# A change to a kernel

A Trainium2 kernel in Tile. Each change is traced through the code before it is run; then its result is given, and at the end why.

## The inputs

From the reference program:

~~~python
D_MODEL = 1024
BATCH = 1
SEQ = 512
DEPTH = 1
HEAD_DIM = 64
N_FOX_HEADS = 8
N_DIL_HEADS = 8
FOX_WIDTH = N_FOX_HEADS * HEAD_DIM
DIL_WIDTH = N_DIL_HEADS * HEAD_DIM
MIX_WIDTH = FOX_WIDTH + DIL_WIDTH
IN_WIDTH = 3 * FOX_WIDTH + N_FOX_HEADS + 3 * DIL_WIDTH
DILATION_PATTERNS = ((128, 1), (512, 4), (2048, 16))
Q_BLOCK = 128
RMS_EPS = 1e-6
NEG_INF = -1e30
PEER_HEADS = 8
PEER_NKEYS = 128
PEER_EXPERTS = PEER_NKEYS * PEER_NKEYS
PEER_TOPK = 16
PEER_QDIM = 256
PEER_HALF = PEER_QDIM // 2
PEER_CHUNK = 128
N_RET_HEADS = 8
RET_HEAD_DIM = D_MODEL // N_RET_HEADS
RET_WIDTH = N_RET_HEADS * RET_HEAD_DIM
RET_CHUNK = 128
ROPE_BASE = 10000.0
CONV_WIDTH = D_MODEL
CONV_GROUPS = 8
CONV_K = 3
FFN_HIDDEN = -(-8 * D_MODEL // (3 * 256)) * 256
EPS = 1e-6
N_MOD = 6
IN_SPLITS = [RET_WIDTH, RET_WIDTH, RET_WIDTH, RET_WIDTH,
             CONV_WIDTH, CONV_WIDTH, CONV_WIDTH,
             D_MODEL, D_MODEL]
IN_COLS = sum(IN_SPLITS)
_drawn_inputs = setup_inputs
def setup_inputs(seed=0):
    out = dict(first_inputs(seed))
    for name, value in second_inputs(seed + 1).items():
        if name != "x":
            out[name + "_2"] = value
    return out
def setup_inputs(seed=0):
    import zlib
    import numpy as np
    out = dict(_drawn_inputs(seed))
    spreads = {}
    factors = {'b_forget': 23.696,
     'ada_b_2': 3.128,
     'norm_mix_g_2': 8.0,
     'ret_w_out_2': 2.751,
     'norm_ffn_g_2': 64.0,
     'final_norm_g_2': 7.828}
    for name, (base, spread) in spreads.items():
        noise = np.random.default_rng([zlib.crc32(name.encode()), seed]).standard_normal(out[name].shape)
        drawn = base * np.exp(spread * noise) if base else spread * noise
        out[name] = __import__('jax').numpy.asarray(drawn.astype(out[name].dtype))
    for name, factor in factors.items():
        out[name] = (out[name] * factor).astype(out[name].dtype)
    return out
~~~

## The kernel

This version passes the check below. Parts that the changes do not touch are left out, as marked.

~~~python
from contextlib import ExitStack, contextmanager
import numpy as np
import concourse.bass as bass
import concourse.tile as tile
from concourse import mybir
from concourse._compat import with_exitstack
F32 = mybir.dt.float32
F32R = mybir.dt.float32r
BF16 = mybir.dt.bfloat16
I32 = mybir.dt.int32
U32 = mybir.dt.uint32
AF = mybir.ActivationFunctionType
OP = mybir.AluOpType
AX = mybir.AxisListType
T = 512
D = 1024
KD = 8
NTB = 4
NH = 8
HD = 64
HB = 22
NEXP = 16384
EPS = 1e-6
NEG = -1e30
LOW = -3.0e38
FP16 = mybir.dt.float16
ND = 3
GT = ND * 128
GSCALE = 2.0 ** 14
LEAD = 34
FAR = 20
NA = 5
LQ = (3,)
LU = (3,)
MT = 3
PACE = 1.0
ME = 8
MG = 1
GB = 8
VT = 3
NROW = 3
CAND = [(a, 16 // (a + 1)) for a in range(16)]
NCAND = sum(n for _, n in CAND)
def f32(ap):
    return ap.bitcast(F32)
def some(ap, s):
    return ap.rearrange("p (b t) -> p b t", t=128)[:, s]
ALL = slice(0, 4)
HALF = (slice(0, 2), slice(2, 4))
TAIL = (slice(0, 4, 3), slice(1, 3))
class Stats:
    def __init__(self, b):
        self.b = b
        self.ps = b.bank("at", "st")
        self.sum = b.tmp.tile([128, T], F32, tag="sum", bufs=1, name="sum")
        self.first = True
    def add(self, k, x, s=ALL):
        b, nc = self.b, self.b.nc
        sq = self.sum if k == 0 else b.tmp.tile([128, T], F32, tag="sq", bufs=2, name="sq")
        nc.scalar.activation(some(sq, s), some(x, s), AF.Square)
        if 0 < k < KD - 1:
            nc.vector.tensor_tensor(some(self.sum, s), some(self.sum, s), some(sq, s), OP.add)
        if k >= KD - 2:
            src = sq if k == KD - 1 else self.sum
            for tb in range(NTB)[s]:
                nc.tensor.matmul(self.ps[:, tb:tb + 1], lhsT=src[:, tb * 128:tb * 128 + 128], rhs=b.mean_w,
                                 start=self.first, stop=k == KD - 1, skip_group_check=True)
                self.first = False
    def mean(self, s=ALL):
        return self.ps[:, s]
class Builder:
    def __init__(self, ctx, tc, a, out):
        self.nc = tc.nc
        self.tc = tc
        self.a = a
        self.out = out
        ep = ctx.enter_context
        self.const = ep(tc.tile_pool(name="const", bufs=1))
        dram = ep(tc.tile_pool(name="dram", bufs=1, space=bass.MemoryType.DRAM))
        self.dr = {"negc": dram.tile([8, T], F32, name="negc_d"),
                   "gates": dram.tile([128, GT // 16, 128, 16], F32, name="gates_d"),
                   "gel": dram.tile([FAR, 128, GT], F32, name="gel_d")}
        self.big = ep(tc.tile_pool(name="big", bufs=1))
        self.w = ep(tc.tile_pool(name="w", bufs=3))
    @contextmanager
    def phase(self, name, slots, t2, banks, small=2):
        self.nt2, self.banks = t2, banks
        with ExitStack() as s:
            if slots:
                self.act = s.enter_context(self.tc.tile_pool(name="act" + name, bufs=slots, reuse_waits="tile"))
            self.tmp = s.enter_context(self.tc.tile_pool(name="tmp" + name, bufs=2, reuse_waits="tile"))
            self.small = s.enter_context(self.tc.tile_pool(name="small" + name, bufs=small, reuse_waits="tile"))
            self.psp = s.enter_context(self.tc.tile_pool(name="ps" + name, bufs=1, space=bass.MemoryType.PSUM, reuse_waits="tile"))
            yield
    def bank(self, tag, name, shape=(128, 512)):
        return self.psp.tile(list(shape), F32, tag=tag, bufs=self.banks[tag], name=name)
    def slot(self, shape, dt, name):
        return self.act.tile(shape, dt, tag="slot", name=name)
    def mm(self, name="mm"):
        return self.bank("mm", name)
    def t2(self, name, dt=F32, shape=(128, 512)):
        return self.tmp.tile(list(shape), dt, tag="t2", bufs=self.nt2, name=name)
    def wload(self, src, shape, low=None, to=None):
        nc = self.nc
        ws = self.w.tile(shape, F32, tag="ws", bufs=4, name="ws")
        nc.sync.dma_start(ws, src)
        wh, wl = to or (self.w.tile(shape, F32R, tag=n, bufs=3, name=n) for n in ("wh", "wl"))
        nc.scalar.activation(wh, ws, AF.Copy)
        (low or nc.vector).tensor_tensor(wl, ws, f32(wh), OP.subtract)
        return wh, wl
    def mm3(self, out, wh, wl, xh, xl, first, last):
        mm = self.nc.tensor.matmul
        mm(out, lhsT=wh, rhs=xh, start=first, stop=False)
        mm(out, lhsT=wh, rhs=xl, start=False, stop=False)
        mm(out, lhsT=wl, rhs=xh, start=False, stop=last)
    def proj_chunk(self, out, src, xh, xl, nk=KD, per=None, low=None):
        per = per or nk
        for k0 in range(0, nk, per):
            n = min(per, nk - k0)
            wh, wl = self.wload(src[:, k0:k0 + n, :], [128, n, 128], low)
            for k in range(n):
                self.mm3(out, wh[:, k], wl[:, k], xh[:, k0 + k], xl[:, k0 + k],
                         k0 + k == 0, k0 + k == nk - 1)
    def proj_nat(self, dst, src, xh, xl, copy, tags, tbs=range(NTB)):
        mm = self.nc.tensor.matmul
        acc = [self.bank(t, "nat") for t in tags]
        for b in range(4):
            wh, wl = self.wload(src[b], [128, 2, 512])
            for tb, o in zip(tbs, acc):
                t = slice(tb * 128, tb * 128 + 128)
                for j in range(2):
                    k = 2 * b + j
                    mm(o, lhsT=xh[:, k, t], rhs=wh[:, j], start=k == 0, stop=False)
                    mm(o, lhsT=xh[:, k, t], rhs=wl[:, j], start=False, stop=False)
                    mm(o, lhsT=xl[:, k, t], rhs=wh[:, j], start=False, stop=k == KD - 1)
            if b < 3:
                yield
        for tb, o in zip(tbs, acc):
            copy(tb, dst[:, tb], o)
        yield
    def split(self, hi, lo, src):
        self.nc.scalar.activation(hi, src, AF.Copy)
        self.nc.vector.tensor_tensor(lo, src, f32(hi), OP.subtract)
    def rsqrt(self, ms, name, eps=EPS):
        nc = self.nc
        v, w, y, t = (self.small.tile(list(ms.shape), F32, name=f"{name}{i}") for i in range(4))
        nc.vector.tensor_scalar(v, ms, float(eps), None, op0=OP.add)
        nc.vector.tensor_scalar(t.bitcast(I32), v.bitcast(I32), 1, None, op0=OP.logical_shift_right)
        nc.vector.tensor_scalar(y.bitcast(I32), t.bitcast(I32), -1.0, float(0x5F3759DF), op0=OP.mult, op1=OP.add)
        nc.vector.tensor_scalar(w, v, -0.5, None, op0=OP.mult)
        for _ in range(3):
            nc.vector.tensor_tensor(t, y, y, OP.mult)
            nc.vector.tensor_tensor(t, t, w, OP.mult)
            nc.vector.scalar_tensor_tensor(y, t, 1.5, y, op0=OP.add, op1=OP.mult)
        return y
    def spread(self, r, p=None):
        n = r.shape[1]
        if p is None:
            p = self.bank("at", "spread", (128, 4, 128))
        for i in range(n):
            self.nc.tensor.transpose(p[:, i], r[:, i:i + 1].to_broadcast([128, 128]), self.ident)
        return p[:, :n]
    def consts(self):
        nc, a, c = self.nc, self.a, self.const
        self.hT = self.big.tile([128, KD, T], F32, name="hT")
        self.xh = self.big.tile([128, KD, T], F32R, name="xh")
        self.xl = self.big.tile([128, KD, T], F32R, name="xl")
        self.xt = self.big.tile([128, D], F32, name="xt")
        self.mean_w = c.tile([128, 1], F32, name="mean_w")
        nc.vector.memset(self.mean_w, 1.0 / D)
        self.vec = c.tile([128, a["vecs"].shape[1]], F32, name="vec")
        nc.scalar.dma_start(self.vec, a["vecs"])
        self.ones1 = c.tile([128, 1], F32, name="ones1")
        nc.vector.memset(self.ones1, 1.0)
        o = self.a["vec_off"]
        self.v = {n: self.vec[:, o[n]:o[n] + w] for n, w in self.a["vec_w"].items()}
    def consts2(self):
        nc, a, c = self.nc, self.a, self.const
        self.ident = c.tile([128, 128], F32, name="ident")
        nc.sync.dma_start(self.ident, a["k_ident"])
        tri = c.tile([128, 128], F32, name="tri")
        nc.sync.dma_start(tri, a["k_tri"])
        self.bf = c.tile([8, 1], F32, name="bf")
        nc.sync.dma_start(self.bf, a["b_forget"])
        self.identb = c.tile([128, 128], BF16, name="identb")
        nc.vector.tensor_copy(self.identb, self.ident)
        self.tri = c.tile([128, 128], BF16, name="trib")
        nc.vector.tensor_copy(self.tri, tri)
    def ada(self, j):
        nc, a = self.nc, self.a
        if j == 0:
            self.cs = self.const.tile([128, KD], F32, name="cs")
            nc.scalar.activation(self.cs, self.v["c"], AF.Silu)
            self.mod = self.const.tile([128, 48], F32, name="mod")
        acc = self.tmp.tile([128, D], F32, tag="fa", bufs=2, name="ada")
        for k in range(KD):
            w = self.w.tile([128, D], F32, tag="ws", bufs=4, name="ws")
            nc.sync.dma_start(w, a["ada_w"][j, k])
            f = self.cs[:, k:k + 1]
            if k == 0:
                nc.scalar.activation(acc, w, AF.Copy, scale=f)
            elif k < NA:
                nc.vector.scalar_tensor_tensor(acc, w, f, acc, op0=OP.mult, op1=OP.add)
            else:
                nc.scalar.activation(w, w, AF.Copy, scale=f)
                nc.gpsimd.tensor_tensor(acc, acc, w, OP.add)
        p = self.bank("pt", "adaps")
        for m in range(8):
            nc.tensor.matmul(p[:, m:m + 1], lhsT=acc[:, m * 128:m * 128 + 128], rhs=self.ones1,
                             start=True, stop=True)
        nc.vector.tensor_tensor(self.mod[:, j * 8:j * 8 + 8], p[:, 0:8],
                                self.v["ada_b"][:, j * 8:j * 8 + 8], OP.add)
        if j == 5:
            self.gs = self.const.tile([128, 16], F32, name="gs")
            for i, (g, sc) in enumerate((("norm_mix_g", 1), ("norm_ffn_g", 4))):
                nc.vector.scalar_tensor_tensor(self.gs[:, i * 8:i * 8 + 8], self.mod[:, sc * 8:sc * 8 + 8], 1.0,
                                               self.v[g], op0=OP.add, op1=OP.mult)
    def norm_split(self, s, g, r, shift=None, each=None, p=None):
        nc = self.nc
        rs = self.spread(r, p)
        for k in range(KD):
            xh, xl = some(self.xh[:, k], s), some(self.xl[:, k], s)
            y = some(self.t2("y"), slice(0, r.shape[1]))
            nc.vector.scalar_tensor_tensor(y, some(self.hT[:, k], s), g[:, k:k + 1], rs, op0=OP.mult, op1=OP.mult)
            if shift is not None:
# ... lines 226 to 232 left out
            if shift is None or k % 2:
                (nc.gpsimd if k % 2 else nc.vector).tensor_tensor(xl, y, f32(xh), OP.subtract)
            if each:
                each(k, y)
    def proj_halves(self, outs, srcs, mid):
        w = [self.wload(i, [128, KD, 128], self.nc.gpsimd) for i in srcs]
        for h in range(2):
            if h:
                mid()
            t = slice(256 * h, 256 * h + 256)
            for o, (wh, wl) in zip(outs, w):
                for k in range(KD):
                    self.mm3(o[:, t], wh[:, k], wl[:, k], self.xh[:, k, t], self.xl[:, k, t], k == 0, k == KD - 1)
    def attention(self):
# ... lines 247 to 252 left out
        r = self.const.tile([128, NTB], F32, name="r1")
# ... lines 254 to 257 left out
        for b in range(4):
# ... lines 259 to 263 left out
            if b == 3:
                self.consts2()
                for k in range(KD):
                    st.add(k, self.hT[:, k])
                nc.vector.tensor_copy(r, self.rsqrt(st.mean(), "n1"))
            next(half[0])
        for _ in range(2):
            next(half[1])
        self.norm_split(ALL, g, r)
        for _ in half[1]:
            pass
        mh = self.slot([128, KD, T], F32R, "mixh")
        ml = self.slot([128, KD, T], F32R, "mixl")
        qk = self.qk(0)
        p = self.mm("fg")
        self.proj_chunk(p, a["w_in_t"][16], xh, xl)
        self.forget(p)
        for c in range(8):
            ahead = self.qk(c + 1) if c < 7 else None
            self.heads(c, *qk, v, mh, ml)
            qk = ahead
            if 1 <= c <= 6:
                self.ada(c - 1)
        self.half1 = self.const.tile([128, 2], F32, name="half1")
        def after(h, st):
            r = self.rsqrt(st.mean(HALF[h]), "n2")
            if h == 0:
                self.norm_split(HALF[0], self.v["norm2_g"], r)
            else:
                nc.vector.tensor_copy(self.half1, r)
        self.resid(a["w_out"], mh, ml, ("mm", "mm"), after)
    def qk(self, c):
        nc, a, xh, xl = self.nc, self.a, self.xh, self.xl
        kind = c // 4
        ks, qh, ql = ([self.tmp.tile([128, T], F32R, tag=f"{n}{i}", name=n) for i in range(2)]
                      for n in ("ks", "qh", "ql"))
        p = self.mm("q")
        self.proj_chunk(p, a["w_in_t"][8 * kind + c % 4], xh, xl)
        for i in range(2):
            u = p[64 * i:64 * i + 64]
            nc.gpsimd.memset(f32(ql[i][64:128]), 0.0)
            nc.scalar.activation(qh[i][0:64], u, AF.Copy, scale=HD ** -0.5)
            nc.scalar.activation(qh[i][64:128], u, AF.Copy, scale=HD ** -0.5)
            nc.vector.scalar_tensor_tensor(ql[i][0:64], u, HD ** -0.5, f32(qh[i][0:64]),
                                           op0=OP.mult, op1=OP.subtract)
        p = self.mm("k")
        self.proj_chunk(p, a["w_in_t"][8 * kind + 4 + c % 4], xh, xl)
        for i in range(2):
            u = p[64 * i:64 * i + 64]
            nc.scalar.activation(ks[i][0:64], u, AF.Copy)
            nc.vector.tensor_tensor(ks[i][64:128], u, f32(ks[i][0:64]), OP.subtract)
        return ks, qh, ql
    def heads(self, c, ks, qh, ql, v, mh, ml):
        nc, a = self.nc, self.a
        fox = c < 4
        den = self.small.tile([128, NTB, 2], F32, name="den")
        o = self.bank("o", "o", (128, NTB, 2, HD))
        bias = []
        for i in range(2):
            h = 2 * (c % 4) + i
            b = self.tmp.tile([128, T], F32, tag="bias", bufs=3, name="bias")
            if fox:
                nc.sync.dma_start(b, self.dr["negc"][h].partition_broadcast(128))
            else:
                nc.sync.dma_start(b, a["k_dil"][:, h])
            bias.append(b)
        for tb in range(NTB):
            n = 128 * (tb + 1)
            w = max(n, 256)
            t = slice(tb * 128, n)
            for i in range(2):
                s = self.bank("at", "s")
                nc.tensor.matmul(s[:, :w], lhsT=qh[i][:, t], rhs=ks[i][:, :w], start=True, stop=False)
                nc.tensor.matmul(s[:, :w], lhsT=ql[i][:, t], rhs=ks[i][:, :w], start=False, stop=not fox)
                if fox:
                    nc.tensor.matmul(s[:, t], lhsT=self.identb, rhs=self.tri, start=False, stop=True)
                b = bias[i][:, :n] if fox else bias[i][:, 512 - n:]
                e = self.tmp.tile([128, T], F32, tag="e", bufs=4, name="e")
                m = self.small.tile([128, 1], F32, tag="m", bufs=4, name="m")
                nc.vector.tensor_tensor_reduce(e[:, :n], s[:, :n], b, scale=-1.0, scalar=3.0e38,
                                               op0=OP.add, op1=OP.min, accum_out=m)
                nc.scalar.activation(e[:, :n], e[:, :n], AF.Exp, bias=m, scale=-1.0, accum_out=den[:, tb, i:i + 1])
                pt = self.bank("pt", "pt", (128, 4, 128))
                for sb in range(tb + 1):
                    nc.tensor.transpose(pt[:, sb], e[:, sb * 128:sb * 128 + 128], self.ident)
                pts = self.tmp.tile([128, 4, 128], F32, tag="pts", bufs=3, name="pts")
                if i:
                    nc.vector.tensor_copy(pts[:, :tb + 1], pt[:, :tb + 1])
                else:
                    nc.scalar.activation(pts[:, :tb + 1], pt[:, :tb + 1], AF.Copy)
                for sb in range(tb + 1):
                    nc.tensor.matmul(o[:, tb, i], lhsT=pts[:, sb],
                                     rhs=v[:, sb, (2 * c + i) * HD:(2 * c + i + 1) * HD],
                                     start=sb == 0, stop=sb == tb)
        rd = self.small.tile([128, NTB, 2], F32, name="rd")
        nc.vector.reciprocal(rd, den)
        mix = self.tmp.tile([128, NTB, 2, HD], F32, tag="mix", bufs=1, name="mix")
        nc.vector.tensor_tensor(mix, o, rd[:, :, :, None].to_broadcast([128, NTB, 2, HD]), OP.mult)
        p = self.bank("pt", "mt")
        for tb in range(NTB):
            nc.tensor.transpose(p[:, tb * 128:tb * 128 + 128], mix[:, tb].rearrange("p i d -> p (i d)"), self.ident)
        self.split(mh[:, c], ml[:, c], p)
    def resid(self, w, xh, xl, tags, after, gate=None):
        nc = self.nc
        st = Stats(self)
        def add(m, p, t, s):
            h = self.hT[:, m, t]
            if gate is None:
                nc.vector.tensor_tensor(h, p[:, t], h, OP.add)
            else:
                nc.vector.scalar_tensor_tensor(h, p[:, t], gate[:, m:m + 1], h, op0=OP.mult, op1=OP.add)
            st.add(m, self.hT[:, m], s)
        n = KD - len(tags)
        for m in range(n):
            p = self.mm("res")
            self.proj_chunk(p, w[m], xh, xl)
            add(m, p, slice(0, T), ALL)
        keep = self.slot([128, KD - n, 2, KD, 128], F32R, "wlast")
        ws = [self.wload(w[m], [128, KD, 128], to=(keep[:, m - n, 0], keep[:, m - n, 1])) for m in range(n, KD)]
        ps = [self.bank(t, "res") for t in tags]
        for h in range(2):
            t = slice(256 * h, 256 * h + 256)
            for m in range(n, KD):
                p, (wh, wl) = ps[m - n], ws[m - n]
                for k in range(KD):
                    self.mm3(p[:, t], wh[:, k], wl[:, k], xh[:, k, t], xl[:, k, t], k == 0, k == KD - 1)
                add(m, p, t, HALF[h])
            after(h, st)
    def forget(self, p):
        nc = self.nc
        f1, f2 = (self.tmp.tile([8, 2, T], F32, tag="fa", bufs=2, name="fg") for _ in range(2))
        z, m, e, u = f1[:, 0], f1[:, 1], f2[:, 0], f2[:, 1]
        nc.vector.tensor_scalar(z, p[0:8], self.bf, None, op0=OP.add)
        nc.vector.scalar_tensor_tensor(m, z, -1.0, z, op0=OP.mult, op1=OP.min)
        nc.scalar.activation(e, m, AF.Exp)
        nc.vector.tensor_scalar(u, e, 1.0, None, op0=OP.add)
        nc.vector.tensor_scalar(m, u, 1.0, None, op0=OP.subtract)
        nc.vector.tensor_tensor(e, e, m, OP.subtract)
        nc.vector.reciprocal(m, u)
        nc.vector.tensor_tensor(e, e, m, OP.mult)
        nc.scalar.activation(m, u, AF.Ln)
        nc.vector.tensor_tensor(e, e, m, OP.add)
        nc.vector.scalar_tensor_tensor(e, z, 0.0, e, op0=OP.min, op1=OP.subtract)
        nc.vector.memset(z, 1.0)
        nc.vector.tensor_tensor_scan(u, z, e, 0.0, op0=OP.mult, op1=OP.add)
        nc.vector.tensor_scalar(z, u, -1.0, None, op0=OP.mult)
        nc.scalar.dma_start(self.dr["negc"], z)
    def queries(self):
        nc, a = self.nc, self.a
        xh, xl = self.xh, self.xl
        xp = {}
        def xt(k, y):
            if k % 4 == 0:
                xp[0] = self.bank("at", "xt")
            nc.tensor.transpose(xp[0][:, k % 4 * 128:k % 4 * 128 + 128], y[:, 1], self.ident)
            if k % 4 == 3:
                nc.scalar.activation(self.xt[:, k // 4 * 512:k // 4 * 512 + 512], xp[0], AF.Copy)
        self.ef = self.big2.tile([128, NTB, 8, 16], F32, name="ef")
        self.g = self.big2.tile([128, NTB, 8, 16], F32, name="g")
        pend = None
        for c in range(16):
            if c % 4 == 0:
                tv = self.small.tile([128, 4, NTB, 16], F32, name="tv")
                ti = self.small.tile([128, 4, NTB, 16], U32, name="ti")
            if c == 0:
                ps = [self.mm("q") for _ in range(3)]
                self.proj_halves(ps, [a["wq"][i] for i in range(3)],
                                 lambda: self.norm_split(HALF[1], self.v["norm2_g"], self.half1, each=xt))
            if c < 3:
                p = ps[c]
            else:
                p = self.mm("q")
                self.proj_chunk(p, a["wq"][c], xh, xl, low=nc.vector if c % 4 in LQ else nc.gpsimd)
            q = self.t2("qc")
            nc.scalar.activation(q, p, AF.Copy)
            sk = self.tmp.tile([128, 128], F32, tag="sk", bufs=3, name="sk")
            nc.sync.dma_start(sk, a["subkeys"][c])
            s = self.bank("at", "sp", (128, 4, 128))
            for tb in range(NTB):
                nc.tensor.matmul(s[:, tb], lhsT=q[:, tb * 128:tb * 128 + 128], rhs=sk,
                                 start=True, stop=True)
            sc = self.tmp.tile([128, 4, 128], F32, tag="sc", bufs=3, name="sc")
            nc.scalar.activation(sc, s, AF.Copy)
            for tb in range(NTB):
                self.top16(sc[:, tb], tv[:, c % 4, tb], ti[:, c % 4, tb])
            self.more(nc.vector if c % 4 in LU else nc.gpsimd)
            if pend is not None:
                next(pend, None)
            if c % 4 == 3:
                pend = self.level2(c // 4, tv, ti)
        for _ in pend:
            for _ in range(MT):
                self.more(nc.gpsimd)
    def level2(self, grp, tv, ti):
        nc = self.nc
        tf = self.small.tile([128, 4, NTB, 16], F32, name="tf")
        nc.scalar.activation(tf, ti, AF.Copy)
        v = tv.rearrange("p (h q) t k -> p h q t k", q=2)
        x = tf.rearrange("p (h q) t k -> p h q t k", q=2)
        x1 = self.small.tile([128, 2, NTB, 16], F32, name="x1")
        nc.scalar.activation(x1, x[:, :, 0], AF.Copy, scale=128.0)
        cand = self.small.tile([128, 2, NTB, NCAND], F32, name="cand")
        cidx = self.small.tile([128, 2, NTB, NCAND], F32, name="cidx")
        o = 0
        for i, n in CAND:
            sh = [128, 2, NTB, n]
            nc.vector.tensor_tensor(cand[:, :, :, o:o + n], v[:, :, 1, :, 0:n],
                                    v[:, :, 0, :, i:i + 1].to_broadcast(sh), OP.add)
            nc.gpsimd.tensor_tensor(cidx[:, :, :, o:o + n], x[:, :, 1, :, 0:n],
                                    x1[:, :, :, i:i + 1].to_broadcast(sh), OP.add)
            o += n
        yield
        cv = self.small.tile([128, 2, NTB, 16], F32, name="cv")
        ci = self.small.tile([128, 2, NTB, 16], U32, name="ci")
        cf = self.small.tile([128, 2, NTB, 16], FP16, name="cf")
        for h in range(2):
            for tb in range(NTB):
                self.top16(cand[:, h, tb], cv[:, h, tb], ci[:, h, tb])
            nc.scalar.activation(cf[:, h], ci[:, h], AF.Copy)
        e = self.small.tile([128, 2, NTB, 16], F32, name="ex")
        nc.vector.tensor_tensor(e, cv, cv[:, :, :, 0:1].to_broadcast([128, 2, NTB, 16]), OP.subtract)
        nc.scalar.activation(e, e, AF.Exp)
        yield
        for h in range(2):
            for tb in range(NTB):
                oh = self.tmp.tile([128, NCAND, 16], FP16, tag="oh", bufs=3, name="oh")
                nc.vector.tensor_tensor(oh, self.iotac, cf[:, h, tb, None, :].to_broadcast([128, NCAND, 16]),
                                        OP.is_equal)
                ov = self.tmp.tile([128, NCAND, 16], F32, tag="ov", bufs=2, name="ov")
                (nc.vector if grp == 3 and tb % 2 else nc.gpsimd).tensor_tensor(ov, oh, cidx[:, h, tb, :, None].to_broadcast([128, NCAND, 16]), OP.mult)
                nc.vector.tensor_reduce(self.ef[:, tb, 2 * grp + h], ov.rearrange("p c k -> p k c"),
                                        axis=AX.X, op=OP.add)
            if h == 0:
                yield
        z = self.small.tile([128, 2, NTB], F32, name="z")
        nc.vector.tensor_reduce(z, e, axis=AX.X, op=OP.add)
        nc.vector.reciprocal(z, z)
        nc.vector.tensor_tensor(self.g[:, :, 2 * grp:2 * grp + 2].rearrange("p t h k -> p h t k"), e,
                                z[:, :, :, None].to_broadcast([128, 2, NTB, 16]), OP.mult)
    def top16(self, s, v, i):
        nc = self.nc
        n = s.shape[-1]
        nc.vector.max(v[:, 0:8], s)
        nc.vector.max_index(i[:, 0:8], v[:, 0:8], s)
        r = self.small.tile([128, 128], F32, tag="rest", bufs=2, name="rest")
        nc.vector.match_replace(r[:, :n], v[:, 0:8], s, LOW)
        nc.vector.max(v[:, 8:16], r[:, :n])
        nc.vector.max_index(i[:, 8:16], v[:, 8:16], r[:, :n])
    def gates(self):
        nc = self.nc
        eu = self.small.tile([128, NTB, 128], U32, bufs=1, name="eu")
        nc.vector.tensor_copy(eu, self.ef.rearrange("p t h k -> p t (h k)"))
        self.eidx = self.big2.tile([128, 128], U32, name="eidx")
        nc.vector.tensor_copy(self.eidx, eu[:, NTB - 1])
        self.gt = self.big2.tile([128, 128], F32, name="gt")
        nc.vector.tensor_copy(self.gt, self.g[:, NTB - 1].rearrange("p h k -> p (h k)"))
        iu = self.small.tile([128, 2, ND, 128], U32, bufs=1, name="iu")
        nc.vector.tensor_scalar(iu[:, 0], eu[:, :ND], 7, None, op0=OP.logical_shift_right)
        nc.vector.tensor_scalar(iu[:, 1], eu[:, :ND], 127, None, op0=OP.bitwise_and)
        iff = self.small.tile([128, 2, ND, 128], F32, bufs=1, name="iff")
        nc.vector.tensor_copy(iff, iu)
        iT = [self.small.tile([128, GT], FP16, bufs=1, name=f"iT{j}") for j in range(2)]
        gT = [self.small.tile([128, GT], FP16, bufs=1, name=f"gT{j}") for j in range(2)]
        for j in range(3):
            p = self.bank("at", "it")
            for tb in range(ND):
                src = iff[:, j, tb] if j < 2 else self.g[:, tb].rearrange("p h k -> p (h k)")
                nc.tensor.transpose(p[:, tb * 128:tb * 128 + 128], src, self.ident)
            if j < 2:
                nc.scalar.activation(iT[j], p[:, :GT], AF.Copy)
            else:
                nc.scalar.activation(gT[0], p[:, :GT], AF.Copy, scale=GSCALE)
                nc.vector.scalar_tensor_tensor(gT[1], p[:, :GT], GSCALE, gT[0], op0=OP.mult, op1=OP.subtract)
        for c in range(GT // 16):
            gs = self.tmp.tile([128, 128, 16], F32, tag="gs", bufs=2, name="gst")
            for q in range(2):
                t0 = 16 * c + 8 * q
                o = [self.tmp.tile([128, 128, 8], FP16, tag=f"o{j}", name=f"o{j}") for j in range(4)]
                def bc(x):
                    return x[:, None, t0:t0 + 8].to_broadcast([128, 128, 8])
                nc.vector.tensor_tensor(o[0], self.iota8, bc(iT[0]), OP.is_equal)
                nc.vector.tensor_tensor(o[1], self.iota8, bc(iT[1]), OP.is_equal)
                nc.vector.tensor_tensor(o[2], o[1], bc(gT[0]), OP.mult)
                nc.gpsimd.tensor_tensor(o[3], o[1], bc(gT[1]), OP.mult)
                for w in range(2):
                    p = self.bank("g", "gp", (128, 4, 128))
                    for t in range(4):
                        i = 4 * w + t
                        nc.tensor.matmul(p[:, t], lhsT=o[0][:, :, i], rhs=o[2][:, :, i], start=True, stop=False)
                        nc.tensor.matmul(p[:, t], lhsT=o[0][:, :, i], rhs=o[3][:, :, i], start=False, stop=True)
                    nc.scalar.activation(gs[:, :, 8 * q + 4 * w:8 * q + 4 * w + 4],
                                         p.rearrange("p t i -> p i t"), AF.Copy, scale=1.0 / GSCALE)
            nc.sync.dma_start(self.gd[:, c], gs)
            if c % MG == 0:
                self.more()
    def more(self, low=None):
        i = self.un
        if i - FAR >= min(128, self.vn + LEAD):
            return
        self.un += 1
        j = i - FAR if i >= FAR else 128 - FAR + i
        h = self.gel.tile([128, GT], F32, tag="gel", bufs=LEAD, name="gel")
        if i < 128:
            self.upart(j, h, low)
        if i < FAR:
            self.nc.sync.dma_start(self.dr["gel"][i], h)
            return
        if i >= 128:
            self.nc.sync.dma_start(h, self.dr["gel"][i - 128])
        self.hid[j] = h
    def upart(self, j, h, low):
        nc = self.nc
        wh, wl = self.wload(self.a["u_blk"][j], [128, KD, 128], low)
        p = self.pu.tile([128, GT], F32, tag="u", bufs=2, name="up")
        for k in range(KD):
            self.mm3(p, wh[:, k], wl[:, k], self.xh[:, k, :GT], self.xl[:, k, :GT], k == 0, k == KD - 1)
        nc.scalar.activation(h, p, AF.Gelu)
    def vprep(self, j, low):
        nc = self.nc
        if j % GB == 0:
            self.gr = self.tmp.tile([128, GT // 16, GB, 16], F32, tag="gr", bufs=2, name="gr")
            nc.sync.dma_start(self.gr, self.gd[:, :, j:j + GB, :])
        w = self.hid.pop(j)
        wv = w.rearrange("p (c t) -> p c t", t=16)
        nc.vector.tensor_tensor(wv, wv, self.gr[:, :, j % GB], OP.mult)
        ah = self.tmp.tile([128, GT], F32R, tag="ah", bufs=VT, name="ah")
        al = self.tmp.tile([128, GT], F32R, tag="al", bufs=VT, name="al")
        self.split(ah, al, w)
        vh, vl = self.wload(self.a["v_blk"][j], [128, D], low)
        return j, ah, al, vh, vl
    def vmul(self, tb, q, j, ah, al, vh, vl):
        mm = self.nc.tensor.matmul
        t = slice(tb * 128, tb * 128 + 128)
        d = slice(q * 512, q * 512 + 512)
        o = self.oacc[2 * tb + q]
        mm(o, lhsT=ah[:, t], rhs=vh[:, d], start=j == 0, stop=False)
        mm(o, lhsT=ah[:, t], rhs=vl[:, d], start=False, stop=False)
        mm(o, lhsT=al[:, t], rhs=vh[:, d], start=False, stop=j == 127)
    def row(self, table, j):
        u = self.tmp.tile([128, D], F32, tag="row", bufs=NROW, name="row")
        self.nc.gpsimd.indirect_dma_start(out=u, out_offset=None, in_=self.a[table],
                                          in_offset=bass.IndirectOffsetOnAxis(ap=self.eidx[:, j:j + 1], axis=0))
        return u
    def gather_step(self, i):
        nc = self.nc
        if i == 0:
            self.hg = self.small.tile([128, 128], F32, bufs=1, name="hg")
            self.wg = self.small.tile([128, 128], F32, bufs=1, name="wg")
            self.acc = self.tmp.tile([128, D], F32, tag="acc", bufs=1, name="acc")
        if i < 128:
            u = self.row("peer_u", i)
            scr = self.tmp.tile([128, D], BF16, tag="scr", bufs=1, name="scr")
            nc.vector.tensor_tensor_reduce(scr, u, self.xt, scale=1.0, scalar=0.0,
                                           op0=OP.mult, op1=OP.add, accum_out=self.hg[:, i:i + 1])
            return
        j = i - 128
        if j == 0:
            nc.scalar.activation(self.wg, self.hg, AF.Gelu)
            nc.vector.tensor_tensor(self.wg, self.wg, self.gt, OP.mult)
        u = self.row("peer_v", j)
        if j == 0:
            nc.vector.tensor_scalar(self.acc, u, self.wg[:, 0:1], None, op0=OP.mult)
        else:
            nc.vector.scalar_tensor_tensor(self.acc, u, self.wg[:, j:j + 1], self.acc, op0=OP.mult, op1=OP.add)
    def back(self, tb, q, src):
        nc = self.nc
        p = self.pu.tile([128, 4, 128], F32, tag="u", bufs=2, name="bk")
        for j in range(4):
            nc.tensor.transpose(p[:, j], src[:, j * 128:j * 128 + 128], self.ident)
        h = self.hT[:, 4 * q:4 * q + 4, tb * 128:tb * 128 + 128]
        nc.vector.tensor_tensor(h, p, h, OP.add)
        sq = self.tmp.tile([128, 4, 128], F32, tag="row", bufs=NROW, name="sqt")
        nc.scalar.activation(sq, h, AF.Square)
        for j in range(4):
            k = 4 * q + j
            nc.tensor.matmul(self.st4[:, tb], lhsT=sq[:, j], rhs=self.gw[:, k], start=k == 0, stop=k == 7)
    def between(self, s, p):
        nc = self.nc
        v = self.small.tile([128, 2, 2], F32, name="v4")
        nc.vector.tensor_scalar(v[:, 0], self.st4[:, s, 0], EPS, None, op0=OP.add)
        nc.vector.scalar_tensor_tensor(v[:, 1], v[:, 0], EPS, self.st4[:, s, 1], op0=OP.mult, op1=OP.add)
        r = self.rsqrt(v, "n3", 0.0)
        nc.vector.tensor_copy(self.r1[:, s], r[:, 0])
        if p is None:
            nc.vector.tensor_copy(self.half1, r[:, 1])
        else:
            self.norm_split(s, self.gg, r[:, 1], self.mod[:, 0:8], p=p)
    def peer(self):
        nc, tc = self.nc, self.tc
        self.hid = {}
        self.un = self.vn = 0
        with ExitStack() as s:
            self.gd = self.dr["gates"]
            self.big2 = s.enter_context(tc.tile_pool(name="big2", bufs=1, reuse_waits="tile"))
            self.gel = s.enter_context(tc.tile_pool(name="gel", bufs=1, reuse_waits="tile"))
            self.pu = s.enter_context(tc.tile_pool(name="pu", bufs=1, space=bass.MemoryType.PSUM, reuse_waits="tile"))
            with self.phase("q", 0, 4, {"mm": 3, "at": 3}):
                self.iotac = self.small.tile([128, NCAND, 16], FP16, bufs=1, name="iotac")
                nc.gpsimd.iota(self.iotac, pattern=[[1, NCAND], [0, 16]], base=0, channel_multiplier=0,
                               allow_small_or_imprecise_dtypes=True)
                self.queries()
            with self.phase("g", 0, 1, {"at": 2, "g": 4}):
                self.iota8 = self.small.tile([128, 128, 8], FP16, bufs=1, name="iota8")
                nc.gpsimd.iota(self.iota8, pattern=[[1, 128], [0, 8]], base=0, channel_multiplier=0,
                               allow_small_or_imprecise_dtypes=True)
                self.gates()
            with self.phase("e", 0, 2, {"acc": 6}):
                self.oacc = [self.bank("acc", f"oacc{i}") for i in range(6)]
                last = []
                for _ in range(ME):
                    self.more(nc.gpsimd)
                done, spent, total = 0, 0, 256 - self.un
                with tc.manual_schedule(engines={mybir.EngineType.Pool}):
                    for j in range(128):
                        ahead = min(128, self.un)
                        self.more(nc.gpsimd)
                        ahead = min(128, self.un) - ahead
                        x = self.vprep(j, None if ahead else nc.gpsimd)
                        if j < 128 - VT:
                            for i in range(6):
                                self.vmul(i // 2, i % 2, *x)
                        else:
                            last.append(x)
                        self.vn = j + 1
                        spent += 1 + ahead
                        while done < (256 if j == 127 else min(256, 256 * PACE * spent / total)):
                            self.gather_step(done)
                            done += 1
                self.gw = self.small.tile([128, KD, 2], F32, bufs=1, name="gw")
# ... lines 693 to 696 left out
                self.gg = self.const.tile([128, KD], F32, name="gg")
                nc.vector.tensor_tensor(self.gg, gf, self.gs[:, 0:8], OP.mult)
                self.r1 = self.const.tile([128, NTB], F32, name="rn")
                for tb in range(ND):
                    for q in range(2):
                        for x in last:
                            self.vmul(tb, q, *x)
                        o = self.tmp.tile([128, 512], F32, tag="row", bufs=NROW, name="oev")
# ... lines 705 to 729 left out
        for dst, turn, add in ((self.sin, 0.0, 0.0), (self.cos, 0.25, np.pi / 2)):
# ... lines 731 to 789 left out
        def after(h, st):
            r = self.rsqrt(st.mean(HALF[h]), "n4")
            if h == 0:
                self.norm_split(HALF[0], self.gs[:, 8:16], r, self.mod[:, 24:32])
            else:
                nc.vector.tensor_copy(self.half1, r)
# ... lines 796 to 821 left out
        def add(m, p, t, s):
            h = self.hT[:, m, t]
            nc.vector.scalar_tensor_tensor(h, p[:, t], self.mod[:, 40 + m:41 + m], h, op0=OP.mult, op1=OP.add)
            st.add(m, self.hT[:, m], s)
# ... lines 826 to 851 left out
    def ret_head(self, h, xh, xl, v, zh, zl):
        nc, a = self.nc, self.a
        qk = []
        for sec in range(2):
# ... lines 856 to 860 left out
            q = self.tmp.tile([128, T], F32, tag="rq", bufs=3, name="rq")
# ... lines 862 to 865 left out
        dec = self.tmp.tile([128, T], F32, tag="dec", name="dec")
        nc.sync.dma_start(dec, a["k_decay"][h])
        sc = self.tmp.tile([128, 1280], F32, tag="rsc", bufs=1, name="rsc")
# ... lines 869 to 880 left out
        st = self.small.tile([128, 4, 6], F32, name="st")
        mv = self.small.tile([128, 4, 2], F32, name="mv")
# ... lines 883 to 899 left out
    def conv_chunk(self, m, xh, xl, ch, cl):
# ... lines 901 to 907 left out
        u = self.tmp.tile([128, T + 2], F32, tag="u", name="uu")
# ... lines 909 to 921 left out
def body(ctx, tc, a, out):
    b = Builder(ctx, tc, a, out)
    b.consts()
    with b.phase("a", 3, 2, {"at": 2, "mm": 2, "o": 2, "pt": 2}):
        b.attention()
    b.peer()
    with b.phase("s", 5, 3, {"at": 2, "pt": 1, "o": 1, "mm": 4}):
        b.mixer()
    with b.phase("f", 6, 5, {"at": 2, "mm": 4}):
        b.ffn()
def cols(w):
    k, n = w.shape
    return np.ascontiguousarray(w.reshape(k // 128, 128, n // 128, 128).transpose(2, 1, 0, 3))
def rows(w):
    n = w.shape[1]
    return np.ascontiguousarray(w.reshape(4, 2, 128, n // 512, 512).transpose(3, 0, 2, 1, 4))
def part(v):
    return np.ascontiguousarray(v.reshape(-1, 128).T)
def layout(x):
# ... lines 941 to 944 left out
    t = [w[:, 0:1024], w[:, 1544:2568], w[:, 1536:1664]]
    f["w_in_t"] = cols(np.concatenate(t, axis=1))
    f["w_in_v"] = rows(np.concatenate([w[:, 1024:1536], w[:, 2568:3080]], axis=1))
    f["b_forget"] = np.ascontiguousarray(i["b_forget"].reshape(8, 1))
    f["w_out"] = cols(i["w_out"][0])
# ... lines 950 to 967 left out
    vec = {"norm1_g": part(i["norm1_g"]), "norm2_g": part(i["norm2_g"]), "normf_g": part(i["normf_g"]),
# ... lines 969 to 971 left out
           "inv_freq": np.concatenate([inv, inv]).astype(np.float32).reshape(128, 1)}
    f["vecs"] = np.ascontiguousarray(np.concatenate(list(vec.values()), axis=1))
    p = np.arange(128)
    f["k_ident"] = np.eye(128, dtype=np.float32)
    f["k_tri"] = np.where(p[None, :] <= p[:, None], 0.0, NEG).astype(np.float32)
    d = p[:, None] - np.arange(T)[None, :] + 384
    mult = ((d >= 0) & (d <= 128)).astype(np.int64) + ((d >= 0) & (d % 4 == 0)) + ((d >= 0) & (d % 16 == 0))
# ... lines 979 to 992 left out
def kernel(**inputs):
# ... lines 994 to 999 left out
    for n, v in arrays.items():
        feed[f"in_{n}"] = v
        a[n] = nc.dram_tensor(f"in_{n}", v.shape, mybir.dt.from_np(v.dtype), kind="ExternalInput").ap()
    out = nc.dram_tensor("out_0", (128, KD, T), F32, kind="ExternalOutput").ap()
# ... lines 1004 to 1009 left out
~~~

## The check

Each version is built for the chip and then run in the instruction-level simulator with its race detector on. The run must end, and the outputs must be finite and agree with the reference within bounds. A version can fail by a data race, a semaphore race, a deadlock, NaN or inf, wrong values, a read of memory that it has not written, or a refusal by the build. The simulator fills memory that was never written with NaN and refuses most reads of bytes that still belong to an earlier tile. Tile gives a tile its slot at its first write; tiles of one tag take their slots in the order in which the code first writes them, while other ready work may be reordered; a deadlock over slots is found when the kernel is built.

## Change 1, to the kernel above

~~~diff
--- before.py
+++ after.py
@@ -32,7 +32,7 @@
 NA = 5
 LQ = (3,)
 LU = (3,)
-MT = 3
+MT = 2
 PACE = 1.0
 ME = 8
 MG = 1
@@ -451,6 +451,15 @@
                 next(pend, None)
             if c % 4 == 3:
                 pend = self.level2(c // 4, tv, ti)
+        for _ in range(2):
+            next(pend)
+            for _ in range(MT):
+                self.more(nc.gpsimd)
+        nc.scalar.activation(self.g, self.g, AF.Exp)
+        z = self.small.tile([128, NTB, 8], F32, name="z")
+        nc.vector.tensor_reduce(z, self.g, axis=AX.X, op=OP.add)
+        nc.vector.reciprocal(z, z)
+        nc.vector.tensor_tensor(self.g, self.g, z[:, :, :, None].to_broadcast([128, NTB, 8, 16]), OP.mult)
         for _ in pend:
             for _ in range(MT):
                 self.more(nc.gpsimd)
@@ -480,9 +489,8 @@
             for tb in range(NTB):
                 self.top16(cand[:, h, tb], cv[:, h, tb], ci[:, h, tb])
             nc.scalar.activation(cf[:, h], ci[:, h], AF.Copy)
-        e = self.small.tile([128, 2, NTB, 16], F32, name="ex")
+        e = self.g[:, :, 2 * grp:2 * grp + 2].rearrange("p t h k -> p h t k")
         nc.vector.tensor_tensor(e, cv, cv[:, :, :, 0:1].to_broadcast([128, 2, NTB, 16]), OP.subtract)
-        nc.scalar.activation(e, e, AF.Exp)
         yield
         for h in range(2):
             for tb in range(NTB):
@@ -495,11 +503,6 @@
                                         axis=AX.X, op=OP.add)
             if h == 0:
                 yield
-        z = self.small.tile([128, 2, NTB], F32, name="z")
-        nc.vector.tensor_reduce(z, e, axis=AX.X, op=OP.add)
-        nc.vector.reciprocal(z, z)
-        nc.vector.tensor_tensor(self.g[:, :, 2 * grp:2 * grp + 2].rearrange("p t h k -> p h t k"), e,
-                                z[:, :, :, None].to_broadcast([128, 2, NTB, 16]), OP.mult)
     def top16(self, s, v, i):
         nc = self.nc
         n = s.shape[-1]
~~~

### Trace

1. Hunks in order.
- `MT = 3` becomes `MT = 2`: fewer `self.more(nc.gpsimd)` calls after the query loop. It touches the tags `ws`, `wh`, `wl`, `u`, `gel`, the counter `self.un` and the dict `self.hid`.
- In `queries`, two explicit `next(pend)` trips with `more` calls, then one Exp, one reduce, one reciprocal and one multiply over all of `self.g`. A new tile `z` of [128, NTB, 8] F32 comes from `self.small`.
- In `level2`, `e` stops being a small tile and becomes a permuted view of `self.g`; its Exp goes.
- At the end of `level2`, the per-group z, reciprocal and multiply into `self.g` go.

2. Generator trips: is every group's `e` written before the whole-tile Exp? `level2` yields after the candidates (first), after `e` (second), and after h == 0 of the one-hot part (third), then ends. Group 0 is created at c=3 and advanced at c=4, 5, 6, 7, so its `e` is written at c=5 and it ends at c=7 in `next(pend, None)`. The next line then creates group 1, which writes `e` at c=9 and ends at c=11. Group 2 writes at c=13 and ends at c=15, after which `pend = level2(3, ...)`. After the loop, the first new `next(pend)` reaches yield one and the second reaches yield two, past `nc.vector.tensor_tensor(e, cv, ...)` for grp=3. Neither call can raise StopIteration, because a third yield remains. The Exp stands after both.

3. Coverage of `self.g`, which is [128, 4, 8, 16]. Group grp writes heads `2 * grp:2 * grp + 2`: 0–1, 2–3, 4–5, 6–7. All 4 token blocks and 16 entries are written each time, because the view is [128, 2, 4, 16] and `cv` has that shape. So 4 × 128 = 512 elements per partition are written before `nc.scalar.activation(self.g, self.g, AF.Exp)` reads 512. No unwritten bytes are read.

4. Does anything touch `self.g` a second time, or read it between the raw difference and the normalised value? The remaining part of `level2(3)` after yield two holds `oh`, `ov` and the reduce into `self.ef`; none names `e` or `self.g`, and the final multiply is removed. The other reader is `gates`, through `self.g[:, NTB - 1]` and `self.g[:, tb]`, which runs after `queries` returns. Exp therefore applies exactly once to each group, and each group is divided exactly once.

5. Values. `cv[..., 0:1]` is the greatest of the 16, so each difference is at most 0 and exp lies in [0, 1], with one entry equal to 1. The reduce runs over k in `self.g`, giving z[p, t, h] ≥ 1; the reciprocal is finite. `z[:, :, :, None].to_broadcast([128, NTB, 8, 16])` lines up t and h with the natural order of `self.g`. The old form used h, t order on both sides and a permuted output. The softmax is the same.

6. Operand legality. The new `e` output has free strides h 16, t 128, k 1: three free dims in fp32 SBUF. The removed multiply used that very view as its output, and `cv` and its broadcast have at most three free dims. The whole-tile multiply has a contiguous [4, 8, 16] input and output, and z with a zero inner step. The reduce input is [128, 4, 8, 16] and its output [128, 4, 8], over the free axis, which the Trainium skill allows on VectorE, while a partition-axis reduce would not be. ScalarE reads and writes SBUF fp32 in place. Every start is partition 0, so two SBUF inputs begin in the same quadrant.

7. Ordering across engines. DVE writes four pieces of `self.g`, ACT reads and rewrites it, DVE reduces it into z, inverts z, then multiplies. The Trainium skill warns that a same-engine read-after-write on VectorE is stale without a semaphore, so the reduce → reciprocal → multiply chain needs waits. All these accesses name tiles that Tile tracks, with no critical section around them, and Tile emits the waits. The removed instructions carried no explicit waits. The DVE write of group 3 precedes the Exp as a tracked overlap, since its view lies inside the range that the Exp names.

8. Tags and slots. `self.g` is one `big2` tile, first written by group 0's `e` at c=5 rather than at the old multiply at c=7, with no competitor on its slot. `ex` is gone: 512 bytes × 2 fewer. `z` grows from 32 to 128 bytes, × 2. The small pool shrinks. Phase q now has a single `z` tile, so no slot wait arises from it. `tf`, `x1`, `cand`, `cidx` and `cf` of group 3 stay live through the new block, but the block allocates none of those tags, so nothing waits on their release.

9. The `MT` counts. Sixteen calls occur in the loop, one per c. After it: 2 + 2 from the new loop, then `for _ in pend` trips once (yield three) for 2 more, and the generator ends. `self.un` is 22, where the old code gave 16 + 9 = 25. Is some tile among the first `FAR` = 20 missed? i=0..19 are stored to `dr["gel"]` and i=20, 21 enter `hid[0]`, `hid[1]`; 22 exceeds 20, and the bookkeeping is by counter in any case.

10. `gates` runs `more` for c=0..23, giving 46 (old 49). Phase e then calls `more` ME = 8 times. The guard is `i - FAR >= min(128, self.vn + LEAD)`, which with vn=0 stops at i=54. Now 46 + 8 = 54, all eight working; before, 49 + 5 = 54 with three returning early. So `total = 256 - self.un` = 202 both ways, and `hid` holds 0..33.

11. `gel` slots: is there a cycle at 34 buffers? i=0..19 release after their DMA to DRAM. At un=54 the live tiles are i=20..53, exactly 34. At j=0, `more` sees 34 >= 34 and returns; `vprep(0)` pops `hid[0]`; then vn=1 admits i=54, whose slot comes from i=20, just consumed. From j=0 on the state matches the old run. At j=74, i=128 is requested and reads `dr["gel"][0]`, stored long before.

12. The three uparts that moved into phase e (i=46, 47, 48) take `low=nc.gpsimd` where `gates` gave vector. GpSimd reads `ws` and `wh` and writes `wl`, all SBUF, and `xh`/`xl` are still those of the PEER input there. They stand before the `manual_schedule` block, need weight loads and `u` banks, and depend on nothing inside the block. The i=49..53 calls already ran in that position.

13. Added ACT neighbours: the whole Exp sits after two Gelu evacuations and before group 3's remaining `more` calls. It waits only for DVE's `e`, which waits for `top16` of group 3; none of those waits on a later ACT instruction. The `cf` copies precede it in code. No cycle is visible.

14. Weighing. The left-out lines are not reached by the altered names. The riskiest new access is the Exp over all of `self.g`, which would read unwritten bytes if group 3 were late; the second `next(pend)` of `for _ in range(2)` closes that. The next risk, the prefetch count, is closed by 46 + 8 = 54 meeting the LEAD cap exactly. No fault was found, so the forecast is a pass.

Verdict before the run: it passes the check (chance of passing: 95 in 100).

### Result

The version passed the check.

## Why change 1 passed

A near version read memory that it had not written, or went out of bounds:

~~~text
RuntimeError: Attempt to read data for sbuf tensor g_2954 (id: 508) accessed memory that's potentially conflicting with
  - mixh_467 (line 98, id: 66)
~~~

From that version to this one:

~~~diff
--- before.py
+++ after.py
@@ -452,5 +452,8 @@
             if c % 4 == 3:
                 pend = self.level2(c // 4, tv, ti)
-        next(pend)
+        for _ in range(2):
+            next(pend)
+            for _ in range(MT):
+                self.more(nc.gpsimd)
         nc.scalar.activation(self.g, self.g, AF.Exp)
         z = self.small.tile([128, NTB, 8], F32, name="z")
@@ -458,6 +461,4 @@
         nc.vector.reciprocal(z, z)
         nc.vector.tensor_tensor(self.g, self.g, z[:, :, :, None].to_broadcast([128, NTB, 8, 16]), OP.mult)
-        for _ in range(MT):
-            self.more(nc.gpsimd)
         for _ in pend:
             for _ in range(MT):
~~~

The place most likely to break is `nc.scalar.activation(self.g, self.g, AF.Exp)`, which reads all eight heads of `self.g`. Each group's differences now land there directly through `e = self.g[:, :, 2 * grp:2 * grp + 2].rearrange("p t h k -> p h t k")`. Groups 0 to 2 finish inside the query loop, at c=7, 11 and 15. Group 3 is only created at c=15, so it has written nothing when the loop ends. Its subtraction lies between its first and second `yield`; `for _ in range(2):` around `next(pend)` carries it past that point, and heads 6 and 7 are filled before the Exp.

The near version had a single `next(pend)`, which stops at the first `yield`, so heads 6 and 7 were still unwritten. Its message names a read of `g_2954` in memory last held by `mixh_467`, an attention-phase tile. The message names no instruction; the reader is likely that Exp, the first to read the whole tile. The rule comes from the code (where the generator yields) and from the checker's refusal to read bytes of an earlier tile. In the kernel before the change the Exp worked on the group's own `ex` tile and the final multiply wrote `self.g`, so nothing read `self.g` early.

On a chip. No chip run of this version is shown, and a pass in the simulator leaves that open.

The trace in hindsight. The forecast was right. Steps 2 and 3 decided it: two advances put group 3's `e` before the Exp, and four groups of 128 cover 512.

Step 8, "`tf`, `x1`, `cand`, `cidx` and `cf` of group 3 stay live": at the new block only `cidx` and `cf` still have readers to come; `tf` and `x1` are last read before the first yield, `cand` before the second.

Step 11, "At j=74, i=128 is requested": i=54 is requested at j=1, so i=128 comes at j=75.

Step 13, "after two Gelu evacuations": the new loop makes 2 × 2 = 4 `more` calls before the Exp, so four (i=16 to 19).

The pass settles, for the simulator, the slot and ordering doubts of steps 7, 8 and 11.

To carry over. When work is moved out of a generator into one operation over the whole tile, count the `next` calls the last generator has received by then, and check that they pass the statement that writes its share of the tile.
